# A change to a kernel

A Trainium2 kernel in raw Bass. Each change is traced through the code before it is run; then its result is given, and at the end why.

## The inputs

From the reference program:

~~~python
D_MODEL = 1024
BATCH = 1
SEQ = 1024
DEPTH = 1
DEC_BATCH = 8
DEC_SEQ = 8
PAST_LEN = 2048
PAGE_SIZE = 128
HEAD_DIM = 64
H_DIFF = 4
H_SB = 8
DIFF_W = H_DIFF * 2 * HEAD_DIM
SB_W = H_SB * HEAD_DIM
MIX_W = DIFF_W + SB_W
N_BUCKETS = 32
MAX_DISTANCE = 128
N_GROUPS = 4
EXPERTS_PER_GROUP = 4
TOP_K_INNER = 2
D_EXPERT = 256
Q_BLOCK = 128
NORM_EPS = 1e-6
SUBLN_EPS = 1e-5
kernel_name = 'hymba_diffattn_stickbreak_hmoe_step'
_drawn_inputs = setup_inputs
def setup_inputs(seed: int = 0) -> dict:
    key = jax.random.key(seed)
    ks = jax.random.split(key, 24)
    n_pages = PAST_LEN // PAGE_SIZE
    n_pool = (DEC_BATCH * n_pages * 5) // 4
    nrm = lambda k, s, sc: jax.random.normal(k, s, jnp.float32) * sc
    page_table = jax.random.permutation(ks[0], n_pool)[:DEC_BATCH * n_pages].reshape(DEC_BATCH, n_pages).astype(jnp.int32)
    return {
        'x_prompt': nrm(ks[1], (BATCH, SEQ, D_MODEL), 1.0),
        'x_sample': nrm(ks[2], (DEC_BATCH, DEC_SEQ, D_MODEL), 1.0),
        'cache_kv_diff': nrm(ks[3], (n_pool, PAGE_SIZE, DEPTH, 2, H_DIFF, 2 * HEAD_DIM), 1.0),
        'cache_kv_sb': nrm(ks[4], (n_pool, PAGE_SIZE, DEPTH, 2, H_SB, HEAD_DIM), 1.0),
        'page_table': page_table,
        'rel_bias': nrm(ks[5], (N_BUCKETS, H_DIFF), 0.5),
        'g_mix': 1.0 + nrm(ks[6], (DEPTH, D_MODEL), 0.02),
        'w_in': nrm(ks[7], (DEPTH, D_MODEL, 3 * MIX_W), D_MODEL ** -0.5),
        'lambda_q1': nrm(ks[8], (DEPTH, HEAD_DIM), 0.1),
        'lambda_k1': nrm(ks[9], (DEPTH, HEAD_DIM), 0.1),
        'lambda_q2': nrm(ks[10], (DEPTH, HEAD_DIM), 0.1),
        'lambda_k2': nrm(ks[11], (DEPTH, HEAD_DIM), 0.1),
        'subln_g': 1.0 + nrm(ks[12], (DEPTH, 2 * HEAD_DIM), 0.02),
        'w_out': nrm(ks[13], (DEPTH, MIX_W, D_MODEL), MIX_W ** -0.5),
        'g_ffn': 1.0 + nrm(ks[14], (DEPTH, D_MODEL), 0.02),
        'w_group': nrm(ks[15], (DEPTH, D_MODEL, N_GROUPS), D_MODEL ** -0.5),
        'b_group': nrm(ks[16], (DEPTH, N_GROUPS), 0.01),
        'w_erouter': nrm(ks[17], (DEPTH, D_MODEL, N_GROUPS, EXPERTS_PER_GROUP), D_MODEL ** -0.5),
        'b_erouter': nrm(ks[18], (DEPTH, N_GROUPS, EXPERTS_PER_GROUP), 0.01),
        'w_gate': nrm(ks[19], (DEPTH, N_GROUPS, EXPERTS_PER_GROUP, D_MODEL, D_EXPERT), D_MODEL ** -0.5),
        'w_up': nrm(ks[20], (DEPTH, N_GROUPS, EXPERTS_PER_GROUP, D_MODEL, D_EXPERT), D_MODEL ** -0.5),
        'w_down': nrm(ks[21], (DEPTH, N_GROUPS, EXPERTS_PER_GROUP, D_EXPERT, D_MODEL), D_EXPERT ** -0.5),
        'g_final': 1.0 + nrm(ks[22], (D_MODEL,), 0.02),
    }
def setup_inputs(seed=0):
    import zlib
    import numpy as np
    out = dict(_drawn_inputs(seed))
    spreads = {}
    factors = {'lambda_k1': 6.469,
     'lambda_q2': 6.595,
     'subln_g': 10.841,
     'b_group': 19.628,
     'b_erouter': 27.828,
     'g_final': 7.972,
     'g_ffn': 3.515}
    for name, (base, spread) in spreads.items():
        noise = np.random.default_rng([zlib.crc32(name.encode()), seed]).standard_normal(out[name].shape)
        drawn = base * np.exp(spread * noise) if base else spread * noise
        out[name] = __import__('jax').numpy.asarray(drawn.astype(out[name].dtype))
    for name, factor in factors.items():
        out[name] = (out[name] * factor).astype(out[name].dtype)
    return out
~~~

## The kernel

This version passes the check below. Parts that the changes do not touch are left out, as marked.

~~~python
import math
from contextlib import ExitStack
import numpy as np
import concourse.bass as bass
from concourse import mybir
from concourse.alu_op_type import AluOpType as ALU
ACT = mybir.ActivationFunctionType
AX = mybir.AxisListType
F32 = mybir.dt.float32
I32 = mybir.dt.int32
F32R = mybir.dt.float32r
D_MODEL = 1024
# ... lines 13 to 27 left out
P = 128
KC = D_MODEL // P
N_SAMPLE = DEC_BATCH * DEC_SEQ
PT = SEQ // P
TILES = PT + 1
# ... lines 33 to 41 left out
ROW_PLACES = 3
# ... lines 43 to 66 left out
    before, t.held = t.held, ExitStack()
    make(*args)
    before.close()
def clear_left(pool, t):
    for one in t.left:
        pool.sem_clear(one)
# ... lines 73 to 87 left out
def project(nc, t):
    with ExitStack() as ctx:
        sems = []
# ... lines 91 to 94 left out
        def sem(name):
            sems.append(t.held.enter_context(nc.semaphore(name)))
            return sems[-1]
# ... lines 98 to 114 left out
        g_T = sb("g_mix_T", [P, KC])
# ... lines 116 to 128 left out
        g_loaded = sem("g_mix_loaded")
        w_loaded = [sem(f"w_in_loaded{k}") for k in range(KC)]
        hi_done, lo_done = sem("xT_hi_done"), sem("xT_lo_done")
        squares, summed, across_sum = sem("squares_done"), sem("squares_summed_by_lane"), sem("squares_summed_across")
        means, rstd = sem("means_done"), sem("rstd_done")
# ... lines 134 to 141 left out
        w_view = t.w_in.rearrange("(k p) n -> k p n", p=P)
        assert all(t.uses.place[use] == n and use[0] == "keys" for n, use in enumerate(t.uses.order[0:AHEAD_PAGES]))
        tables = Tables(nc, ctx, sems, t, [row_ps[:, n, :] for n in range(2)], by_distance)
# ... lines 145 to 159 left out
        with nc.Block() as block:
            @block.sync
            def _(sp):
                def load_xT(n):
                    if n >= TILES:
                        return
                    if n >= XT_PLACES:
                        sp.wait_ge(lo_done, 2 * (n - XT_PLACES) + 2)
                        sp.wait_ge(squares, n - XT_PLACES + 1)
                    sp.dma_start(x_T[:, n % XT_PLACES, :, :], t.xT[n].rearrange("p (k c) -> p k c", c=P))\
# ... lines 170 to 240 left out
            def _(pool):
                for n in range(TILES):
                    pool.wait_ge(means, n + 1)
                    pool.tensor_tensor(ss[:, 1, n:n + 1], ss[:, 0, n:n + 1], t.neg_half[:, :], ALU.pow).then_inc(rstd, 1)
            @block.tensor
            def _(pe):
# ... lines 247 to 276 left out
                                                 start=(k == 0 and m == 0), stop=(k == KC - 1 and m == 2))
                        else:
                            at = slice(a * P, a * P + P)
                            pairs = ((hT_hi, w_hi), (hT_lo, w_hi), (hT_hi, w_lo)) if a < PT else ((hT_hi, w_hi), (hT_hi, w_lo))
                            for m, (h, w) in enumerate(pairs):
                                last = pe.matmul(pj_ps[:, n % PJ_BANKS, :], h[:, k, at], w[g % 2][:, k, :],
                                                 start=(k == 0 and m == 0), stop=(k == KC - 1 and m == len(pairs) - 1))
                    last.then_inc(pj_done, 1)
                def sum_across(n):
                    pe.wait_ge(summed, n + 1)
                    if n >= 2:
                        pe.wait_ge(means, n - 1)
                    pe.matmul(row_ps[:, n % 2, 0:1], diag[:, n * P:n * P + P], t.ones[:, 0:1], start=True, stop=True)\
                      .then_inc(across_sum, 1)
                def rstd_across(c):
                    c0, c1 = CHUNKS[c]
                    if c == 0:
                        pe.wait_ge(diag_done, TILES)
                    pe.matmul(row_ps[:, c % 2, 0:c1 - c0], t.ones[:, :], diag[:, c0:c1], start=True, stop=True)\
                      .then_inc(across, 1)
                for step in steps:
                    g, n, _ = step
                    product(step)
                    if g == 0 and n:
                        for tile in range(2) if n == 1 else (n,):
                            sum_across(tile)
                    for one in turned_after(step):
                        turn_k(one)
                    if number[step] >= last_of(0):
                        after = number[step] - last_of(0)
                        if after < len(CHUNKS):
                            rstd_across(after)
                        elif after < len(CHUNKS) + H_DIFF + 1:
                            tables.bias(pe, after - len(CHUNKS), row_kept)
# ... lines 311 to 317 stand in the diff
                    at, cols = slice(4 * half, 4 * half + 4), slice(n * P, n * P + live(n))
                    low = hT_lo[:, at, cols] if n < PT else hT_hi[:, at, PT * P + N_SAMPLE:PT * P + 2 * N_SAMPLE]
                    dve.tensor_tensor(low, x_T[:, n % XT_PLACES, at, 0:live(n)], hT_hi[:, at, cols].bitcast(F32),
                                      ALU.subtract).then_inc(lo_done, 1)
                def low_w(g, k):
                    dve.wait_ge(w_hi_done, g * KC + k + 1)
                    dve.scalar_tensor_tensor(w_lo[g % 2][:, k, :], w_raw[:, k, :], g_T[:, k:k + 1],
                                             w_hi[g % 2][:, k, :].bitcast(F32), ALU.mult, ALU.subtract)\
                       .then_inc(w_lo_done, 1)
                def keep_turned(step):
                    n, m = turned[step], staged[step]
                    dve.wait_ge(tr_done, n + 1)
                    if m >= 3:
                        dve.wait_ge(qkT_stored[m % 3], 16 * (m // 3))
                    scale, cols = HEAD ** -0.5 if GROUPS[step[0]][1] == "q" else 1.0, 4 * live(step[1])
                    dve.tensor_scalar_mul(qkT[:, m % 3, 0:cols], tr_ps[:, n % 3, 0:cols], scale).then_inc(tr_kept, 1)
                def fold_rows(step):
                    n, r = number[step], in_rows[step]
                    high, low = slice(0, N_SAMPLE), slice(N_SAMPLE, 2 * N_SAMPLE)
                    dve.wait_ge(pj_done, n + 1)
                    if step[0] == 0:
                        dve.wait_ge(rstd, PT + 1)
                    dve.tensor_scalar_mul(low_rows[step[0] > 0], pj_ps[low, n % PJ_BANKS, :], ss[low, 1, PT:PT + 1]).then_inc(low_taken, 1)
                    row_free(dve, r)
                    dve.wait_ge(rows_kept, r)
                    dve.wait_ge(low_taken, folded.index(step) + 1)
                    dve.scalar_tensor_tensor(proj[high, r % 3, :], pj_ps[high, n % PJ_BANKS, :], ss[high, 1, PT:PT + 1], low_rows[step[0] > 0],
                                             ALU.mult, ALU.add).then_inc(rows_kept, 1)
                def keep_columns(step):
                    n, m = number[step], staged[step]
                    c0, c1 = CHUNKS[step[2]]
                    dve.wait_ge(pj_done, n + 1)
                    dve.wait_ge(row_kept, len(CHUNKS))
                    if m >= 3:
                        dve.wait_ge(qkT_stored[m % 3], 16 * (m // 3))
                    dve.tensor_tensor(qkT[:, m % 3, 0:c1 - c0], pj_ps[:, n % PJ_BANKS, 0:c1 - c0], rstd_row[:, c0:c1],
                                      ALU.mult).then_inc(cols_kept, 1)
                def sum_squares(n):
                    dve.wait_ge(squares, n + 1)
                    dve.tensor_reduce(diag[:, n * P:n * P + P], rstd_row[:, 0:D_MODEL].rearrange("p (k c) -> p c k", c=P),
                                      axis=AX.X, op=ALU.add).then_inc(summed, 1)
                def mean_square(n):
                    dve.wait_ge(across_sum, n + 1)
                    dve.tensor_scalar(ss[:, 0, n:n + 1], row_ps[:, n % 2, 0:1], 1.0 / D_MODEL, NORM_EPS, ALU.mult, ALU.add)\
# ... lines 362 to 367 stand in the diff
                        low_x(k - 2)
                sum_squares(0)
                sum_squares(1)
                for step in steps:
                    g, n, _ = step
                    at = number[step] - number[of_group[g][0]]
                    if g == 0 and n >= 2:
                        mean_square(n)
                    if g == 0 and n + 2 < TILES:
                        low_x(2 * n + 4)
                        low_x(2 * n + 5)
                        sum_squares(n + 2)
                    for one in turned_after(step):
                        keep_turned(one)
                    if step == steps[0]:
                        mean_square(0)
                        mean_square(1)
                    if step in in_cols:
                        keep_columns(step)
                    if step in folded:
                        fold_rows(step)
                    if at < KC and g + 1 < len(GROUPS):
                        low_w(g + 1, at)
                    if step == of_group[0][-1]:
                        tables.widen(dve)
                    after = number[step] - last_of(0) - len(CHUNKS)
                    if 0 <= after < H_DIFF + 1:
                        tables.keep(dve, after)
                    if g == 2 and at == 1:
# ... lines 397 to 404 stand in the diff
                    act.activation(hT_hi[:, 4 * half:4 * half + 4, n * P:n * P + live(n)],
                                   x_T[:, n % XT_PLACES, 4 * half:4 * half + 4, 0:live(n)], ACT.Copy).then_inc(hi_done, 1)
                def square(n):
                    if n:
                        act.wait_ge(summed, n)
                    act.activation(rstd_row[:, 0:D_MODEL], x_T[:, n % XT_PLACES, :, :].rearrange("p k c -> p (k c)"),
                                   ACT.Square).then_inc(squares, 1)
                def high_w(g, k):
                    act.wait_ge(w_loaded[k], 16 * (g + 1))
                    if g >= 2 and k == 0:
                        act.wait_ge(pj_done, last_of(g - 2))
                    act.activation(w_hi[g % 2][:, k, :], w_raw[:, k, :], ACT.Copy, scale=g_T[:, k:k + 1])\
                       .then_inc(w_hi_done, 1)
                def keep_rows(step):
                    n, r = number[step], in_rows[step]
                    tile = step[1]
                    act.wait_ge(pj_done, n + 1)
                    if step[0] == 0:
                        act.wait_ge(rstd, tile + 1)
                    row_free(act, r)
                    if r and by_row[r - 1] in folded:
                        act.wait_ge(rows_kept, r)
                    act.activation(proj[:, r % 3, :], pj_ps[:, n % PJ_BANKS, :], ACT.Copy, scale=ss[:, 1, tile:tile + 1])\
                       .then_inc(rows_kept, 1)
                def diagonal(n):
                    act.activation(diag[:, n * P:n * P + P], t.ident[:, :], ACT.Copy, scale=ss[:, 1, n:n + 1])\
                       .then_inc(diag_done, 1)
                def keep_across(c):
                    c0, c1 = CHUNKS[c]
                    act.wait_ge(across, c + 1)
# ... lines 435 to 443 stand in the diff
                        high_x(k - 2)
                act.wait_ge(warm, 1)
                square(0)
                square(1)
                for step in steps:
                    g, n, _ = step
                    at = number[step] - number[of_group[g][0]]
                    if g == 0 and n + 2 < TILES:
                        high_x(2 * n + 4)
                        high_x(2 * n + 5)
                        square(n + 2)
                    if g == 1 and at < len(CHUNKS):
                        keep_across(at)
                    if step in in_rows and step not in folded:
                        keep_rows(step)
                    if g == 0:
                        if n == PT:
                            act.wait_ge(rstd, PT + 1)
                        diagonal(n)
                    if at < KC and g + 1 < len(GROUPS):
                        high_w(g + 1, at)
                    if g == 1 and at == len(CHUNKS) + 1:
                        tables.exps_of_sums(act)
        t.proj_stores = [(rows_stored[u], 16 * len(row_stores[u])) for u in range(3)] + \
            [(qkT_stored[u], 16 * len(range(u, len(staged), 3))) for u in range(3)] + \
            [(v_stored[u], 16 * len(v_stores[u])) for u in range(3)]
        t.left = sems
def table_places(nc, ctx, t):
    def keep(name, shape, dt=F32):
        return ctx.enter_context(nc.sbuf_tensor(name, shape, dt))
    t.q_heads = keep("sample_q_by_head", [P, DEC_BATCH, BLOCKS, 2, DEC_SEQ])
    t.near_dec = keep("near_bias_sample", [P, 2, PAGE + DEC_SEQ])
    t.neg_lambda = keep("neg_lambda", [P, 1])
    t.row_factor = keep("row_factor", [P, 1])
    t.sub_g = keep("sub_g", [P, 1])
    t.pages = keep("page_ids", [1, DEC_BATCH * N_PAGES], I32)
class Tables:
    def __init__(self, nc, ctx, sems, t, banks, by_distance):
        def sb(name, shape, dt=F32):
            return ctx.enter_context(nc.sbuf_tensor(name, shape, dt))
        def sem(name):
            sems.append(t.held.enter_context(nc.semaphore(name)))
            return sems[-1]
# ... lines 487 to 502 left out
    def loads(self, sp):
# ... lines 504 to 507 left out
        sp.dma_start(self.rb[0:N_BUCKETS, 0:H_DIFF], t.rel_bias).then_inc(self.rb_loaded, 16)
        for n, v in enumerate((t.lambda_q1, t.lambda_k1, t.lambda_q2, t.lambda_k2)):
            sp.dma_start(self.lam_in[:, n, :], v.partition_broadcast(P)).then_inc(self.lam_loaded, 16)
        sp.dma_start(self.g_in[:, :], t.subln_g.rearrange("(p a) -> p a", a=1)).then_inc(self.lam_loaded, 16)
        sp.dma_start(self.halves[:, :], t.half_map).then_inc(self.lam_loaded, 16)
        sp.dma_start(t.pages[:, :], t.page_table.rearrange("(a s) n -> a (s n)", a=1)).then_inc(self.pages_loaded, 16)
# ... lines 514 to 708 left out
class PageUses:
    def __init__(self):
# ... lines 711 to 720 left out
        for k in range(BLOCKS):
            self.add(("w_out", None, None, k), n % PAGE_PLACES, held, turns)
# ... lines 723 to 743 left out
def load_page(sp, t, use):
    name, kind, it, s = use
    place = t.uses.place[use]
    for e in range(PAIR):
        page = t.page_ids.of(name, it * PAIR + e, page_at(kind, s))
        src = ((t.cache_kT_d, t.cache_kT_s) if name == "keys" else (t.cache_v_d, t.cache_v_s))[kind]
# ... lines 750 to 752 left out
    kind, it = turn // TURNS, turn % TURNS
    for e in range(PAIR):
        at = SEQ + (it * PAIR + e) * DEC_SEQ
        sp.dma_start(t.new_v[0:DEC_SEQ, turn % 2, e, :, :], (t.new_kvd, t.new_kvs)[kind][at:at + DEC_SEQ, HALF_W:2 * HALF_W])\
          .then_inc(t.new_v_loaded[turn % 2], 16)
def attention(nc, t, kind):
    with ExitStack() as ctx:
        sems = []
# ... lines 761 to 764 left out
        def sem(name):
            sems.append(t.held.enter_context(nc.semaphore(f"{name}_{kind}")))
            return sems[-1]
# ... lines 768 to 865 left out
        with nc.Block() as block:
            @block.sync
            def _(sp):
                def load_next(*step):
                    for use in pages_of_step(kind, step):
# ... lines 871 to 873 left out
                        if after[0] == "w_out":
# ... lines 875 to 877 left out
                def load_w_out(k, place):
                    sp.dma_start(t.w_out_raw(k), t.w_out[k * P:(k + 1) * P, :]).then_inc(t.w_out_loaded[k], 16)
# ... lines 880 to 943 left out
            def _(pool):
# ... lines 945 to 948 left out
                def rstd(it, i):
# ... lines 950 to 956 left out
                if kind == DIFF:
                    for it in range(TURNS):
                        for i in range(PT):
                            rstd(it, i)
# ... lines 961 to 1352 left out
        if kind == STICK:
            sems += t.page_loaded + t.qk_loaded + t.v_loaded + t.oT_stored + [t.near_stick_loaded]
            sems += t.new_v_loaded + [t.new_kT_loaded]
            sems += t.rows_stored + t.qkT_stored + t.v_stored
        t.left = sems
# ... lines 1358 to 1369 left out
def mix_out(nc, t):
    with ExitStack() as ctx:
        sems = []
# ... lines 1373 to 1376 left out
        def sem(name):
            sems.append(t.held.enter_context(nc.semaphore(name)))
            return sems[-1]
# ... lines 1380 to 1387 left out
        g_T = sb("g_ffn_T", [P, KC])
# ... lines 1389 to 1394 left out
        xT = sb("x1T_tile", [P, KC, P])
# ... lines 1396 to 1406 left out
        r_loaded, g_loaded = sem("routers_loaded"), sem("g_ffn_row_loaded")
# ... lines 1408 to 1414 left out
        squares, rstd_step, rstd, h_done = sem("squares2_done"), sem("rstd2_step"), sem("rstd2_done"), sem("h2_done")
# ... lines 1416 to 1418 left out
        step, sums, roots = sem("sample_step"), sem("sample_sums"), sem("sample_roots")
# ... lines 1420 to 1431 left out
        with nc.Block() as block:
            @block.sync
            def _(sp):
# ... lines 1435 to 1450 left out
                with nc.allow_non_contiguous_dma(reason="routers by rows of 4 and 16 columns"):
# ... lines 1452 to 1455 left out
                    sp.dma_start(g_T[:, :], t.g_ffn.rearrange("(k p) -> p k", p=P)).then_inc(r_loaded, 16)
                sp.dma_start(b_route[:, 0:N_GROUPS], t.b_group.partition_broadcast(P)).then_inc(r_loaded, 16)
                sp.dma_start(b_route[:, N_GROUPS:N_LOGITS], t.b_erouter.partition_broadcast(P)).then_inc(r_loaded, 16)
                sp.dma_start(g_row[:, :], t.g_ffn.partition_broadcast(P)).then_inc(g_loaded, 16)
# ... lines 1460 to 1472 left out
            def _(pe):
# ... lines 1474 to 1508 left out
                def route_parts(n):
# ... lines 1510 to 1514 left out
                    for k0 in range(0, KC, GROUPS_OF_K):
                        for j in range(GROUPS_OF_K):
                            last = pe.matmul(parts_ps[ROUTE_COLS * j:ROUTE_COLS * (j + 1), 0:P],
                                             w_route[:, k0 + j, :], xT[:, k0 + j, :],
# ... lines 1519 to 1545 left out
            def _(dve):
# ... lines 1547 to 1553 left out
                def residual(n, c):
                    m = 2 * n + c
                    cols = slice(c * BANK, (c + 1) * BANK)
                    if c == 0:
                        dve.wait_ge(x_loaded[n % 2], 16 * (n // 2 + 1))
                        if n >= 2:
                            dve.wait_ge(x1_stored[n % 2], 16 * (n // 2))
                            dve.wait_ge(h_done, n - 1)
                            dve.wait_ge(squares, n - 1)
# ... lines 1563 to 1566 left out
                def keep_logits(n):
                    dve.wait_ge(lg_done, n + 1)
                    dve.wait_ge(rstd, n + 1)
                    dve.scalar_tensor_tensor(t.logits[:, n, :], lg_ps[:, 0:N_LOGITS], ss[:, n % 2, 2:3], b_route[:, :],
                                             ALU.mult, ALU.add).then_inc(lg_kept, 1)
                def h_rows(n):
                    if n == 0:
                        dve.wait_ge(g_loaded, 16)
                    dve.wait_ge(rstd, n + 1)
# ... lines 1576 to 1601 left out
                def sample_norms():
                    dve.wait_ge(roots, 1)
# ... lines 1604 to 1624 left out
                for k in range(KC):
                    dve.tensor_scalar_mul(w_route[:, k, 0:N_LOGITS], w_rows[:, k, :], g_T[:, k:k + 1]).then_inc(route_ready, 1)
# ... lines 1627 to 1644 left out
            def _(pool):
                clear_left(pool, t)
                pool.memset(zero_y, 0.0).then_inc(zeroed, 1)
                for n in range(TILES):
                    u = n % 2
                    pool.wait_ge(squares, n + 1)
# ... lines 1651 to 1656 left out
                    pool.tensor_tensor(ss[:, u, 2:3], ss[:, u, 1:2], t.neg_half[:, :], ALU.pow).then_inc(rstd, 1)
            @block.scalar
            def _(act):
# ... lines 1660 to 1670 left out
                def square_sum(n):
                    act.wait_ge(x1_done, 2 * n + 2)
                    if n:
                        act.wait_ge(squares, n)
                    if n >= 2:
                        act.wait_ge(rstd_step, n - 1)
                    act.activation(square, x1[:, n % 2, :], ACT.Square, accum_out=ss[:, n % 2, 0:1])\
                       .then_inc(squares, 1)
                def keep_turned(n):
                    for half in range(2):
# ... lines 1681 to 1683 left out
                        act.activation(xT[:, 4 * half:4 * half + 4, :], xT_ps[:, half, :], ACT.Copy).then_inc(xT_kept, 1)
# ... lines 1685 to 1694 left out
                for n in range(TILES):
# ... lines 1696 to 1700 left out
                    if n == 4:
                        act.wait_ge(step, COPIED + 1)
                        act.activation(s_rms[:, :], s_rms[:, :], ACT.Sqrt).then_inc(roots, 1)
                keep_turned(LAST)
                keep_parts(LAST)
        t.left = sems + t.w_out_loaded + t.oT_loaded
# ... lines 1707 to 1711 left out
    t.before = keep("before_less_one", [P, P])
# ... lines 1713 to 1725 left out
def expert_places(nc, ctx, t):
# ... lines 1727 to 1741 left out
    t.x1_loaded = [ctx.enter_context(nc.semaphore(f"x1_loaded{n}")) for n in range(TILES)]
    t.g_final_loaded = ctx.enter_context(nc.semaphore("g_final_loaded"))
    t.w_ahead = [ctx.enter_context(nc.semaphore(f"expert_ahead{n}")) for n in range(W_AHEAD)]
    t.added = ctx.enter_context(nc.semaphore("expert_rows_added"))
    t.rows_loaded = [ctx.enter_context(nc.semaphore(f"slot_rows_loaded{n}")) for n in range(ROW_PLACES)]
# ... lines 1747 to 1753 left out
def gather_rows(pool, t, tile):
    pool.indirect_dma_start(t.slot_rows[:, tile % ROW_PLACES, :], None, t.h2[:, :],
                            bass.IndirectOffsetOnAxis(ap=t.slot_tok[:, tile:tile + 1], axis=0))\
        .then_inc(t.rows_loaded[tile % ROW_PLACES], 16)
def route(nc, t):
    with ExitStack() as ctx:
        sems = []
        def sb(name, shape, dt=F32):
            return ctx.enter_context(nc.sbuf_tensor(name, shape, dt))
        def sem(name):
            sems.append(t.held.enter_context(nc.semaphore(name)))
            return sems[-1]
        G, J, E = N_GROUPS, PER_GROUP, N_EXPERTS
# ... lines 1767 to 1773 left out
        one = sb("one_hot", [P, 2, TILES, J])
# ... lines 1775 to 1817 left out
        with nc.Block() as block:
            @block.vector
            def _(dve):
# ... lines 1821 to 1844 left out
                first_max(el[:, :, :], top[:, 0, :, :], one[:, 0, :, :])
                link(dve.scalar_tensor_tensor(el[:, :, :], one[:, 0, :, :], NEG, el[:, :, :], ALU.mult, ALU.add))
                link(dve.tensor_reduce(top[:, 1, :, :], el[:, :, :], axis=AX.X, op=ALU.max))
                first_max(el[:, :, :], top[:, 1, :, :], one[:, 1, :, :])
                link(dve.tensor_tensor(top[:, 2, :, :], top[:, 1, :, :], top[:, 0, :, :], ALU.subtract))
                t.n_wdiff = done[0]
                for k in range(TOP_K):
                    link(dve.tensor_tensor(hot[:, k, :, :, :], wide(one[:, k, :, :].unsqueeze(2), S4),
# ... lines 1853 to 1989 left out
        t.left = sems + [t.route_loaded]
def load_final_inputs(engine, t):
    engine.dma_start(t.g_final_row, t.g_final.partition_broadcast(P)).then_inc(t.g_final_loaded, 16)
    for n in range(TILES):
        engine.dma_start(t.x1_rows[:, n, :], t.x1[n * P:(n + 1) * P, :]).then_inc(t.x1_loaded[n], 16)
def experts(nc, t):
    with ExitStack() as ctx:
        sems = []
# ... lines 1998 to 2001 left out
        def sem(name):
            sems.append(t.held.enter_context(nc.semaphore(name)))
            return sems[-1]
        class TileCount:
            def __init__(self, name, per):
                self.sem, self.per = sem(name), per
            def reached(self, engine, tile, k=0):
                if tile >= 0:
                    engine.wait_ge(self.sem, tile * self.per + k + 1)
        w_gu, w_dn, rows, rows_loaded = t.w_gu, t.w_dn, t.slot_rows, t.rows_loaded
        gu_split = t.gu_split
        xT = sb("slot_rows_T", [P, 2, 2, KC, P], F32R)
        gate = sb("silu_gate", [P, 2, D_EXPERT])
        act_rows = sb("expert_act", [P, 2, D_EXPERT])
        aT = sb("expert_act_T", [P, 2, FK, P])
        y = sb("expert_out", [P, 2, D_MODEL])
        gu_ps = ps("gate_up_ps", [P, 2, GU])
        xT_ps = ps("slot_rows_T_ps", [P, 2, BANK])
        aT_ps = ps("act_T_ps", [P, BANK])
        y_ps = ps("expert_out_ps", [P, 2, BANK])
        gu_loaded = [sem(f"w_gate_up_loaded{n}") for n in range(W_PLACES)]
        dn_loaded = [sem(f"w_down_loaded{n}") for n in range(W_PLACES)]
        xT_done, xT_hi, xT_kept = TileCount("xT_in_psum", 2), TileCount("xT_hi_kept", 2), TileCount("xT_kept", 2)
        gu_hi, gu_lo = TileCount("w_gate_up_hi", 2), TileCount("w_gate_up_lo", 2)
        gu_done, silu = TileCount("gate_up_in_psum", 1), TileCount("silu_done", 1)
        a_done, aT_done = TileCount("act_done", 1), TileCount("aT_in_psum", 1)
        aT_kept = TileCount("aT_kept", 1)
        y_done = TileCount("y_in_psum", 2)
        y_kept = [TileCount("y_half0_kept", 1), TileCount("y_half1_kept", 1)]
        whole_T = y[:, 1, :].rearrange("p (k c) -> p k c", c=P)
        used_after_norm = len(sems)
        x, g_row = t.x1_rows, t.g_final_row
        ss = sb("sum_squares3", [P, 3, TILES])
        eps = sb("norm_eps", [P, 2])
        out_stored = sem("out_stored")
# ... lines 2037 to 2042 stand in the diff
        def place(engine, tile):
            return engine.value_load(t.tile_place[0:1, tile:tile + 1], min_val=0, max_val=W_PLACES - 1)
        PRODUCTS = ((0, 0), (1, 0), (0, 1))
        with nc.Block() as block:
            @block.sync
            def _(sp):
                for tile in range(MOE_TILES):
                    e = sp.value_load(t.tile_expert[0:1, tile:tile + 1], min_val=0, max_val=N_EXPERTS - 1)
                    load = sp.value_load(t.tile_load[0:1, tile:tile + 1], min_val=0, max_val=1)
                    at = place(sp, tile)
                    if tile < W_AHEAD:
                        sp.wait_ge(t.w_ahead[tile], 48)
                    gu_lo.reached(sp, tile - W_PLACES, 1)
                    if tile == W_PLACES:
                        gu_done.reached(sp, 0)
                    own_wait(sp, t)
                    for n, w in enumerate((t.w_gate, t.w_up)):
                        sp.dma_start(w_gu[:, bass.ds(at, 1), n, :, :].rearrange("p a k n -> p (a k) n"),
                                     w[bass.ds(e, 1), :, :].rearrange("e (p k) n -> p (e k) n", p=P),
                                     cond=load).then_inc(gu_loaded[tile % W_PLACES], 16)
                    y_done.reached(sp, tile - W_PLACES, 1)
                    own_wait(sp, t)
                    sp.dma_start(w_dn[:, bass.ds(at, 1), :, :].rearrange("p a k n -> p (a k) n"),
                                 t.w_down[bass.ds(e, 1), :, :].rearrange("e (k p) n -> p (e k) n", p=P),
                                 cond=load).then_inc(dn_loaded[tile % W_PLACES], 16)
                wanted = sp.value_load(t.adds_wanted[0:1, 0:1], min_val=16 * N_EXPERTS, max_val=16 * MOE_TILES)
                sp.wait_ge(t.added, wanted)
                load_final_inputs(sp, t)
                for n in range(TILES):
                    sp.wait_ge(normed, n + 1)
                    sp.dma_start(t.y[n * P:n * P + live(n), :], x[0:live(n), n, :]).then_inc(out_stored, 16)
                sp.wait_ge(out_stored, 16 * TILES)
            @block.gpsimd
            def _(pool):
                for tile in range(1, ROW_PLACES):
                    gather_rows(pool, t, tile)
                pool.memset(eps[:, 0:1], NORM_EPS).then_inc(eps_ready, 1)
                clear_left(pool, t)
                def add_rows(tile):
                    for c in range(2):
                        y_kept[c].reached(pool, tile)
                    if tile:
                        pool.wait_ge(t.added, 16 * tile)
                    pool.indirect_dma_start(t.x1[:, :], bass.IndirectOffsetOnAxis(ap=t.slot_out[:, tile:tile + 1], axis=0),
                                            y[:, tile % 2, :], None, compute_op=ALU.add).then_inc(t.added, 16)
                behind = ROW_PLACES + 2
                for tile in range(ROW_PLACES, MOE_TILES + behind):
                    if tile < MOE_TILES:
                        xT_done.reached(pool, tile - ROW_PLACES, 1)
                        gather_rows(pool, t, tile)
                    if tile >= behind:
# ... lines 2094 to 2100 stand in the diff
                def turn_rows(tile):
                    pe.wait_ge(rows_loaded[tile % ROW_PLACES], 16 * (tile // ROW_PLACES) + 16)
                    for half in range(2):
                        xT_kept.reached(pe, tile - 1, half)
                        for k in range(4):
                            last = pe.transpose(xT_ps[:, half, k * P:(k + 1) * P],
                                                rows[:, tile % ROW_PLACES, (4 * half + k) * P:(4 * half + k + 1) * P],
                                                t.ident[:, :])
                        last.then_inc(xT_done.sem, 1)
                def gate_up(tile):
                    u = tile % 2
                    if tile == 0:
                        pe.wait_ge(t.w_ahead[0], 48)
                        for k in range(KC):
                            if k % 4 == 0:
                                xT_hi.reached(pe, 0, k // 4)
                            last = pe.matmul(gu_ps[:, 0, :].rearrange("p (c n) -> p c n", c=2), whole_T[:, k, :],
                                             w_gu[:, place_ahead(0), :, k, :], start=(k == 0), stop=(k == KC - 1))
                        last.then_inc(gu_done.sem, 1)
                        return
                    xT_kept.reached(pe, tile, 1)
                    a_done.reached(pe, tile - 2)
                    for k in range(KC):
                        if k % 4 == 0:
                            gu_lo.reached(pe, tile, k // 4)
                        for m, (a, b) in enumerate(PRODUCTS):
                            last = pe.matmul(gu_ps[:, u, :], xT[:, u, a, k, :], gu_split[:, u, b, k, :],
                                             start=(k == 0 and m == 0), stop=(k == KC - 1 and m == 2))
                    last.then_inc(gu_done.sem, 1)
                def turn_act(tile):
                    u = tile % 2
                    a_done.reached(pe, tile)
                    aT_kept.reached(pe, tile - 1)
# ... lines 2134 to 2163 left out
            def _(dve):
# ... lines 2165 to 2173 left out
                def split_rows(tile):
                    for half in range(2):
                        at, u = slice(4 * half, 4 * half + 4), tile % 2
                        xT_hi.reached(dve, tile, half)
                        dve.tensor_tensor(xT[:, u, 1, at, :], xT_ps[:, half, :].rearrange("p (k c) -> p k c", c=P),
                                          xT[:, u, 0, at, :].bitcast(F32), ALU.subtract).then_inc(xT_kept.sem, 1)
# ... lines 2180 to 2185 left out
                def keep_y(tile):
                    u = tile % 2
                    y_done.reached(dve, tile, 1)
                    if tile >= 2:
                        dve.wait_ge(t.added, 16 * (tile - 1))
# ... lines 2191 to 2204 left out
                for m, (n0, n1) in enumerate(NORMS):
                    dve.wait_ge(roots, m + 2)
                    dve.reciprocal(ss[:, 2, n0:n1], ss[:, 1, n0:n1]).then_inc(rstd, 1)
                    dve.wait_ge(rstd, m + 1)
                    for n in range(n0, n1):
                        dve.scalar_tensor_tensor(x[:, n, :], x[:, n, :], ss[:, 2, n:n + 1], g_row, ALU.mult, ALU.mult)\
                           .then_inc(normed, 1)
            @block.scalar
            def _(act):
# ... lines 2214 to 2224 left out
                def split_rows(tile):
                    u = tile % 2
                    for half in range(2):
# ... lines 2228 to 2230 left out
                        act.activation(xT[:, u, 0, at, :] if tile else whole_T[:, at, :],
# ... lines 2232 to 2242 left out
                    act.activation(aT[:, u, :, :], aT_ps[:, 0:FK * P].rearrange("p (k c) -> p k c", c=P), ACT.Copy)\
                       .then_inc(aT_kept.sem, 1)
                def keep_y(tile):
                    u = tile % 2
                    y_done.reached(act, tile, 0)
                    if tile >= 2:
                        act.wait_ge(t.added, 16 * (tile - 1))
                    act.activation(y[:, u, 0:BANK], y_ps[:, 0, :], ACT.Copy, scale=t.slot_gate[:, tile:tile + 1])\
                       .then_inc(y_kept[0].sem, 1)
                act.sem_inc(gu_hi.sem, gu_hi.per)
                split_rows(0)
                for tile in range(MOE_TILES):
                    if tile + 1 < MOE_TILES:
                        split_gu(tile + 1)
                    swish(tile)
                    if tile + 1 == MOE_TILES:
                        act.wait_ge(eps_ready, 1)
                        act.activation(eps[:, 1:2], eps[:, 0:1], ACT.Sqrt).then_inc(roots, 1)
                    if tile + 1 < MOE_TILES:
                        split_rows(tile + 1)
                    keep_act(tile)
                    if tile:
                        keep_y(tile - 1)
                keep_y(MOE_TILES - 1)
                for m, (n0, n1) in enumerate(NORMS):
                    for n in range(n0, n1):
                        act.wait_ge(t.x1_loaded[n], 16)
                        if n:
                            act.wait_ge(squares, n)
                        act.activation(t.square3, x[:, n, :], ACT.Square, accum_out=ss[:, 0, n:n + 1]).then_inc(squares, 1)
                    act.wait_ge(squares, n1)
                    act.activation(ss[:, 1, n0:n1], ss[:, 0, n0:n1], ACT.Sqrt, scale=1.0 / D_MODEL, bias=eps[:, 0:1])\
                       .then_inc(roots, 1)
# ... lines 2276 to 2282 stand in the diff
    ratio = np.maximum(n, 1).astype(np.float32) / np.float32(exact)
    large = exact + (np.log(ratio) / np.float32(math.log(MAX_DISTANCE / exact)) * np.float32(N_BUCKETS - exact))\
        .astype(np.int32)
    return np.where(n < exact, n, np.minimum(large, N_BUCKETS - 1))
def host_constants():
    n = 2 * P - 1 - np.arange(DIST)
    table = np.zeros((N_BUCKETS + 2, DIST), np.float32)
    seen = n >= 0
    table[buckets_of(np.maximum(n, 0))[seen], np.arange(DIST)[seen]] += 1
    table[N_BUCKETS - 1, seen] -= 1
    table[N_BUCKETS, n < 0] = NEG
    table[N_BUCKETS + 1, n <= 0] = NEG
    mask_rows = np.zeros((2, H_DIFF + 1), np.float32)
    mask_rows[0, :H_DIFF] = 1
    mask_rows[1, H_DIFF] = 1
    half = np.arange(P) // DEC_SEQ % 2
    half_map = np.stack([1 - half, half], 1).astype(np.float32)
    rank = np.tile(np.arange(N_GROUPS, 0, -1, dtype=np.float32), (TILES, 1))
    spare = np.zeros((P, TILES), np.float32)
    spare[N_SAMPLE:, PT] = N_SLOTS + np.arange(N_SAMPLE, P)
    before = np.triu(np.ones((P, P), np.float32), 1) - 1
    token = (np.arange(TILES)[None] * P + np.arange(P)[:, None] + 1).astype(np.float32)
    more = {"rank_const": rank, "spare_const": spare,
            "before_const": before, "token_const": token,
# ... lines 2307 to 2313 stand in the diff
def step_kernel(nc, t):
    def scratch(name, shape, dt=F32):
        return nc.dram_tensor(name, shape, dt).ap()
    t.qT = scratch("scratch_qT", (P, BLOCKS, ALL))
    t.kT = scratch("scratch_kT", (P, BLOCKS, ALL))
    t.v_by_head = scratch("scratch_v", (2, KIND_BLOCKS, P, PT, P))
    t.oT = scratch("scratch_oT", (P, BLOCKS, ALL))
    t.bias_dram = scratch("scratch_bias", (H_DIFF + 1, P, DIST))
    t.near_dram = scratch("scratch_near", (H_DIFF, P, NEAR))
    t.x1 = scratch("scratch_x1", (ALL + P, D_MODEL))
    t.h2 = scratch("scratch_h2", (ALL, D_MODEL))
    t.held, t.left = ExitStack(), []
    with ExitStack() as ctx:
        constants(nc, ctx, t)
        t.logits = ctx.enter_context(nc.sbuf_tensor("logits", [P, TILES, N_LOGITS], F32))
        with ExitStack() as att:
            table_places(nc, att, t)
            with ExitStack() as ahead:
                page_places(nc, ahead, t, "pages_ahead")
                t.pages_ahead = t.page_rows
            t.uses = PageUses()
            t.page_loaded = [att.enter_context(nc.semaphore(f"page_loaded{n}")) for n in range(PAGE_PLACES)]
            t.rows_stored = [att.enter_context(nc.semaphore(f"rows_stored{u}")) for u in range(3)]
            t.v_stored = [att.enter_context(nc.semaphore(f"v_by_head_stored{u}")) for u in range(3)]
            t.qkT_stored = [att.enter_context(nc.semaphore(f"qkT_stored{u}")) for u in range(3)]
            stage(t, project, nc, t)
            page_places(nc, att, t, "pages")
            t.sample_o = att.enter_context(nc.sbuf_tensor("sample_o", [P, DEC_BATCH, P], F32))
            t.head_oT = att.enter_context(nc.sbuf_tensor("head_oT", [P, 2, SEQ], F32))
            t.oT_tiles = att.enter_context(nc.sbuf_tensor("oT_tiles", [P, O_PLACES, FAR_BLOCKS, P], F32))
            t.oT_loaded = [ctx.enter_context(nc.semaphore(f"oT_loaded{u}")) for u in range(O_PLACES)]
            t.w_out_raw = lambda k: t.page_rows[:, t.uses.place["w_out", None, None, k], :, :, :].rearrange("p e b n -> p (e b n)")
            taken = {t.uses.place["w_out", None, None, k] for k in range(BLOCKS)}
            t.free_rows = [n for n in range(PAGE_PLACES) if n not in taken]
            t.w_out_loaded = [att.enter_context(nc.semaphore(f"w_out_loaded{k}")) for k in range(BLOCKS)]
            with ExitStack() as heads:
                head_places(nc, heads, t)
                stage(t, attention, nc, t, DIFF)
                stage(t, attention, nc, t, STICK)
            route_constants(nc, ctx, t)
            stage(t, mix_out, nc, t)
        expert_places(nc, ctx, t)
        with ExitStack() as parts:
            t.gu_split = parts.enter_context(nc.sbuf_tensor("w_gate_up_split", [P, 2, 2, KC, GU], F32R))
            stage(t, route, nc, t)
            stage(t, experts, nc, t)
        t.held.close()
def kernel(**inputs):
    import concourse.bacc as bacc
    from types import SimpleNamespace
    from concourse.bass_utils import run_bass_kernel_spmd
    a = {k: np.asarray(v) for k, v in inputs.items()}
    n_pool = a["cache_kv_diff"].shape[0]
    host = host_constants()
    x_sample = a["x_sample"].reshape(N_SAMPLE, D_MODEL)
    host["x"] = np.concatenate([a["x_prompt"].reshape(SEQ, D_MODEL), x_sample, x_sample])
    host["xT"] = host["x"].reshape(TILES, P, KC, P).transpose(0, 3, 2, 1).reshape(TILES, P, KC * P)
    for name, cache in (("d", a["cache_kv_diff"]), ("s", a["cache_kv_sb"])):
        cache = cache.reshape(n_pool, PAGE, 2, KIND_BLOCKS, P)
        host["cache_kT_" + name] = cache[:, :, 0].transpose(0, 3, 2, 1).reshape(n_pool, P, HALF_W)
        host["cache_v_" + name] = cache[:, :, 1].reshape(n_pool, PAGE, HALF_W)
    host["w_erouter"] = a["w_erouter"][0].reshape(D_MODEL, N_EXPERTS)
    host["b_erouter"] = a["b_erouter"][0].reshape(N_EXPERTS)
    for name in ("w_gate", "w_up"):
        host[name] = a[name][0].reshape(N_EXPERTS, D_MODEL, D_EXPERT)
# ... lines 2379 to 2385 stand in the diff
    arrays, dram = {}, {}
    for name in INPUTS:
        arrays[f"in_{name}"] = np.ascontiguousarray(host[name])
        dram[name] = nc.dram_tensor(f"in_{name}", host[name].shape, mybir.dt.from_np(host[name].dtype),
                                    kind="ExternalInput").ap()
    for name in OUTPUTS:
        dram[name] = nc.dram_tensor(f"out_{name}", (ALL, D_MODEL), F32, kind="ExternalOutput").ap()
    step_kernel(nc, SimpleNamespace(**dram))
    r = run_bass_kernel_spmd(nc, [arrays], core_ids=[0]).results[0]
    def rows(name, *shape):
        out = r[f"out_{name}"]
        return out[0:SEQ].reshape(1, SEQ, *shape), out[SEQ:SEQ + N_SAMPLE].reshape(DEC_BATCH, DEC_SEQ, *shape)
    y_p, y_s = rows("y", D_MODEL)
    kvd_p, kvd_s = rows("new_kvd", 1, 2, H_DIFF, 2 * HEAD)
    kvs_p, kvs_s = rows("new_kvs", 1, 2, H_SB, HEAD)
    return y_p, y_s, kvd_p, kvs_p, kvd_s, kvs_s
~~~

## The check

Each version is built for the chip and then run in the instruction-level simulator with its race detector on. The run must end, and the outputs must be finite and agree with the reference within bounds. A version can fail by a data race, a semaphore race, a deadlock, NaN or inf, wrong values, a read of memory that it has not written, or a refusal by the build. The simulator fills memory that was never written with NaN and refuses most reads of bytes that still belong to an earlier tile.

## Change 1, to the kernel above

~~~diff
--- before.py
+++ after.py
@@ -311,7 +311,6 @@
             @block.vector
             def _(dve):
                 tables.zeros(dve)
-                dve.wait_ge(g_loaded, 16)
                 def low_x(m):
                     n, half = m // 2, m % 2
                     dve.wait_ge(hi_done, m + 1)
@@ -362,6 +361,7 @@
                        .then_inc(means, 1)
                 low_x(0)
                 low_x(1)
+                dve.wait_ge(g_loaded, 16)
                 for k in range(KC):
                     low_w(0, k)
                     if k in (4, 5):
@@ -397,8 +397,7 @@
                         tables.rest(dve)
             @block.scalar
             def _(act):
-                with nc.allow_non_contiguous_dma(reason="one small vector"):
-                    act.dma_start(g_T[:, :], t.g_mix.rearrange("(k p) -> p k", p=P)).then_inc(g_loaded, 16)
+                act.dma_start(g_T[:, :], t.g_mix_T).then_inc(g_loaded, 16)
                 def high_x(m):
                     n, half = m // 2, m % 2
                     act.wait_ge(xT_loaded[n % XT_PLACES], 16 * (n // XT_PLACES + 1))
@@ -435,9 +434,9 @@
                     act.activation(rstd_row[:, c0:c1], row_ps[:, c % 2, 0:c1 - c0], ACT.Copy, scale=HEAD ** -0.5)\
                        .then_inc(row_kept, 1)
                 act.activation(rstd_row[:, 0:1], t.neg_half[:, :], ACT.Copy).then_inc(warm, 1)
-                act.wait_ge(g_loaded, 16)
                 high_x(0)
                 high_x(1)
+                act.wait_ge(g_loaded, 16)
                 for k in range(KC):
                     high_w(0, k)
                     if k in (4, 5):
@@ -2037,6 +2036,7 @@
         squares, eps_ready, roots = sem("squares3_done"), sem("norm_eps_ready"), sem("roots3_done")
         rstd, normed = sem("rstd3_done"), sem("out_done")
         NORMS = ((0, 1), (1, 3), (3, 5), (5, 7), (7, TILES))
+        passed_by_norm = [squares, roots, rstd, eps_ready] + t.x1_loaded
         passed_by_all = sems[0:used_after_norm] + t.w_ahead + t.x1_stored + t.h_stored + [t.g_final_loaded]
         def live(n):
             return P if n < PT else N_SAMPLE
@@ -2094,7 +2094,10 @@
                         add_rows(tile - behind)
                 pool.wait_ge(t.added, 16 * MOE_TILES)
                 pool.wait_ge(normed, 1)
-                for one in passed_by_all:
+                for one in passed_by_all + rows_loaded + [t.added]:
+                    pool.sem_clear(one)
+                pool.wait_ge(normed, TILES)
+                for one in passed_by_norm:
                     pool.sem_clear(one)
             @block.tensor
             def _(pe):
@@ -2276,7 +2279,7 @@
         with nc.Block() as block:
             @block.gpsimd
             def _(pool):
-                for one in [one for one in sems if one not in passed_by_all] + t.rows_loaded + t.x1_loaded + [t.added]:
+                for one in [one for one in sems if one not in passed_by_all + passed_by_norm]:
                     pool.sem_clear(one)
 def buckets_of(n):
     exact = N_BUCKETS // 2
@@ -2307,7 +2310,7 @@
             "sum_map": np.tile(np.eye(COL_TILE, dtype=np.float32), (P // COL_TILE, 1)),
             "column_const": np.arange(P, dtype=np.float32)}
     return more | {"bucket_table": table, "mask_rows": mask_rows, "half_map": half_map, "eye": np.eye(P, dtype=np.float32)}
-INPUTS = ["x", "xT", "cache_kT_d", "cache_v_d", "cache_kT_s", "cache_v_s", "page_table", "rel_bias", "g_mix", "w_in", "lambda_q1", "lambda_k1", "lambda_q2",
+INPUTS = ["x", "xT", "cache_kT_d", "cache_v_d", "cache_kT_s", "cache_v_s", "page_table", "rel_bias", "g_mix_T", "w_in", "lambda_q1", "lambda_k1", "lambda_q2",
           "lambda_k2", "subln_g", "w_out", "g_ffn", "w_group", "b_group", "w_erouter", "b_erouter", "w_gate", "w_up",
           "w_down", "g_final", "eye", "bucket_table", "mask_rows", "half_map", "rank_const", "column_const", "spare_const", "before_const", "token_const", "sum_map"]
 OUTPUTS = ["y", "new_kvd", "new_kvs"]
@@ -2379,7 +2382,8 @@
     host["w_down"] = a["w_down"][0].reshape(N_EXPERTS, D_EXPERT, D_MODEL)
     for name in ("page_table", "rel_bias", "g_final"):
         host[name] = a[name]
-    for name in ("g_mix", "w_in", "lambda_q1", "lambda_k1", "lambda_q2", "lambda_k2", "subln_g", "w_out", "g_ffn",
+    host["g_mix_T"] = a["g_mix"][0].reshape(KC, P).T
+    for name in ("w_in", "lambda_q1", "lambda_k1", "lambda_q2", "lambda_k2", "subln_g", "w_out", "g_ffn",
                  "w_group", "b_group"):
         host[name] = a[name][0]
     nc = bacc.Bacc("TRN2", target_bir_lowering=False, num_devices=1)
~~~

### Trace

1. The diff, hunk by hunk.
- Hunks 1 and 2: in `project`, the VectorE `dve.wait_ge(g_loaded, 16)` moves from before all `low_x` calls to after `low_x(0)` and `low_x(1)`.
- Hunk 3: the ScalarE DMA into `g_T` [128, 8] reads `t.g_mix_T` in place of a rearranged `t.g_mix`.
- Hunk 4: the ScalarE wait on `g_loaded` moves behind `high_x(0)` and `high_x(1)`.
- Hunk 5: a new list `passed_by_norm` holds `squares`, `roots`, `rstd`, `eps_ready` and `t.x1_loaded`.
- Hunk 6: GpSimd clears `rows_loaded` and `t.added` after `normed` reaches 1, then waits for `normed >= TILES` (9) and clears `passed_by_norm`.
- Hunk 7: the trailing block clears only what remains of `sems`.
- Hunks 8 and 9: the input `g_mix` becomes `g_mix_T`, built on the host.

2. Layout of the new input. `a["g_mix"]` is (1, 1024), so `a["g_mix"][0].reshape(KC, P).T` is (128, 8), with element [p, k] equal to g[128k + p]. The old view `"(k p) -> p k", p=P` puts g[128k + p] at [p, k] too. `np.ascontiguousarray(host[name])` turns the transpose into real row order, and the dram tensor takes `host[name].shape`, which is (128, 8). Source and destination agree in shape and both are float32. A partition's row is now 8 adjacent floats, or 32 bytes, so removing the permission for a non-contiguous DMA loses nothing. The values in `g_T` are unchanged.

3. Names. `INPUTS` contains `"g_mix_T"`, `host["g_mix_T"]` is set before the loop over `INPUTS`, and `SimpleNamespace(**dram)` makes `t.g_mix_T`. `g_mix` is gone from both `INPUTS` and the host loop, so no KeyError arises there. Does something else read `t.g_mix`? The printed lines have only the replaced DMA. The gain vectors `t.g_ffn` and `t.g_final` remain.

4. VectorE reads of `g_T`. The only printed reader on that engine is `low_w`, through `g_T[:, k:k + 1]`. The new order is `tables.zeros`, `low_x(0)`, `low_x(1)`, wait, then `low_w(0, 0)`. `low_x(0)` waits `hi_done >= 1` and reads `x_T` and `hT_hi`; `low_x(1)` waits for 2. Neither touches `g_T`. Every later `low_w(g + 1, at)` follows the wait on the same queue, so no VectorE read of the gain comes before its landing.

5. ScalarE reads of `g_T`. `high_w` takes `scale=g_T[:, k:k + 1]`. `high_x(0)` and `high_x(1)` wait on `xT_loaded[0] >= 16`, copy halves 0 and 1 of tile 0, and use no gain. Then comes the wait, and then `high_w(0, 0)`. The Trainium skill's DMA page says that only the full 16 means all data has landed; both engines test for exactly 16, and one DMA increments this semaphore, so no other DMA can fill the count.

6. Did the early wait also order something else? On VectorE it followed `tables.zeros` and preceded only the halves of x. The ScalarE DMA is the first printed instruction of its body, so observing its completion carried no other ScalarE work. The warm activation stood before the old ScalarE wait and still stands before it. `high_x` has its own wait for its input, and tile 0 writes `hT_hi` for the first time. Nothing depended on the older place.

7. Could the new places wait in a circle? `high_x(0)` needs only the sync load of x. For `n < XT_PLACES`, `load_xT` waits on neither `lo_done` nor `squares`, so tile 0 loads freely. VectorE then gets `hi_done` 1 and 2. The gain DMA was issued before any of this. There is no cycle.

8. Clearing `t.added` after `normed >= 1`: can a wait on it still be outstanding? Sync waits `t.added >= wanted`, then calls `load_final_inputs`, which feeds `x1_loaded[0]`. ScalarE waits for that, performs the square, then the root increments `roots` to 2. VectorE waits `roots >= 2` before the first `normed`. So the sync wait is behind `normed` 1. ScalarE's `keep_y(MOE_TILES - 1)` stands before its norm loop, hence before `roots` 2. VectorE's `keep_y` waits serve the expert tiles. Its calls are in unprinted lines 2191 to 2204, so their exact order is not seen, but the printed norm loop comes after those lines. GpSimd has passed `t.added >= 16 * MOE_TILES`, which counts every row addition, so no increment follows the clear.

9. Clearing `rows_loaded` at the same point. The printed waiter is TensorE in `turn_rows`, and the writers are `gather_rows`. The rows of tile `MOE_TILES - 1` must be turned before its products, its `y_kept`, and its `add_rows`; GpSimd itself waits on both `y_kept` counts and then on all additions. The TensorE waits therefore lie behind the clear. The gathers' increments have all landed, because each place's last wait asks for its cumulative total. `rows_loaded` is the local list from `t.slot_rows, t.rows_loaded`, so the list sum is valid.

10. The second group needs `normed >= 9`. `NORMS` is (0,1), (1,3), (3,5), (5,7), (7,9): 1 + 2 + 2 + 2 + 2 = 9 increments, so the wait can be met. `normed` comes after `used_after_norm`, so the first clear list does not hold it, and neither does `passed_by_norm`. It keeps its value, and sync's `normed >= n + 1` waits remain valid.

11. Each of those semaphores in turn.
- `roots`: one increment from the eps root plus five; VectorE's waits run 2, 3, 4, 5, 6. The last precedes the last group's `normed`.
- `rstd`: VectorE waits 1 through 5, the last before `normed` 8 and 9; the reciprocals that increment it are awaited there.
- `squares`: ScalarE waits up to 9 before the last root, which VectorE awaits as `roots >= 6`.
- `eps_ready`: ScalarE waits before the eps root, the first `roots` increment; GpSimd made the increment itself.
- `x1_loaded`: ScalarE waits 16 for every n from 0 to 8 before the square, all behind `roots` 6, and each has a single DMA of 16.
All increments and waits therefore precede the clears by a chain through `normed` 9.

12. Does the norm still need anything in the first clear? The printed norm loops use `x1_loaded`, `squares`, `roots`, `rstd`, `normed` and `out_stored`, none of which is cleared at `normed` 1. `g_final_loaded` was cleared there already; its wait would stand in unprinted VectorE lines.

13. The trailing block. With both lists excluded, `sems` leaves `normed` and `out_stored`. Sync finishes with `out_stored >= 16 * TILES` inside the first block. `t.rows_loaded`, `t.x1_loaded` and `t.added` left this list and each appears once in an earlier clear. Nothing is left uncleared or cleared twice.

14. Weighing. No buffer grows, no new operand form reaches an engine, and both moved waits still precede every printed gain read. The riskiest new access is the clear of `t.x1_loaded`, `squares` and `roots` inside the running block; `pool.wait_ge(normed, TILES)` closes it, since the final `normed` follows VectorE's `roots >= 6`. What remains is the unprinted VectorE and TensorE lines. The forecast is a pass.

Verdict before the run: it passes the check (chance of passing: 90 in 100).

### Result

The version failed with a semaphore race.

~~~text
SemaphoreRace: Pool (I-22630) drains, which waits for semaphore $132  to reach 160, the software DGE's count for the DMAs it queued on it, but the semaphore is at 0 after being decremented or cleared by Pool (I-17360) without a dma_reset: on hardware Pool is still waiting (dma_reset the semaphore before clearing it).
~~~

## Trying a fix

The message says that Pool's drain, I-22630, waits for $132 to hold 160, the count of ten DMAs that Pool queued, while Pool's clear I-17360 has set it to 0. Pool queues two kinds of DMA on printed lines of `experts`: `gather_rows` on `rows_loaded` and the row additions on `t.added`. `t.added` ends at `16 * MOE_TILES`, at least 256 since `wanted` has minimum `16 * N_EXPERTS`, so $132 is likely one `rows_loaded` place. The new first list clears both kinds inside the block, before Pool's drain, likely the one at its end. Passed waits do not satisfy that drain. The counts must survive it, so both kinds return to the trailing block, where they passed before. `t.x1_loaded` is fed by sync and can stay in `passed_by_norm`.

~~~diff
--- before.py
+++ after.py
@@ -2095,5 +2095,5 @@
                 pool.wait_ge(t.added, 16 * MOE_TILES)
                 pool.wait_ge(normed, 1)
-                for one in passed_by_all + rows_loaded + [t.added]:
+                for one in passed_by_all:
                     pool.sem_clear(one)
                 pool.wait_ge(normed, TILES)
@@ -2280,5 +2280,5 @@
             @block.gpsimd
             def _(pool):
-                for one in [one for one in sems if one not in passed_by_all + passed_by_norm]:
+                for one in [one for one in sems if one not in passed_by_all + passed_by_norm] + t.rows_loaded + [t.added]:
                     pool.sem_clear(one)
 def buckets_of(n):
~~~

The first block's drain now finds every Pool DMA count intact, and the trailing block clears `rows_loaded` and `t.added` as in the version that passed. Each is still cleared once. The remaining new clears are of compute semaphores and of `t.x1_loaded`, whose DMAs come from sync; all their waits lie behind `normed` 9. The risk is a second fault in those clears or in the moved gain waits, hidden by the first; it looks small. Chance of passing: 92 in 100.

The patched version passed the check.

The failure and this pass together show that `rows_loaded` and `t.added` cannot both be cleared at the early place without a Pool drain or a `dma_reset` before the clears, and the pass shows that the kept clears of `passed_by_norm` stand there. Both sets moved together, so no run shows by itself that `t.added` needed to move; the message does not give the name of $132, nor does a run show which drain complained, and the try's end of the block is a guess. The patched version was not run on a chip. It cures the fault and gives up only those early clears.

## Why change 1 failed

The rule comes from the message: a semaphore that counts DMAs queued by Pool on the software DGE must keep its count until Pool's drain has seen it, unless a `dma_reset` comes before the clear. Before the change, the first block cleared neither Pool-fed set. Both were cleared in the following block, likely after the drain that closes the first.

By the message, hardware would still be waiting.

The trace in hindsight. Step 9 went wrong, and by the same rule so did step 8 for `t.added`. Step 9 rested on "The rows of tile `MOE_TILES - 1` must be turned before its products" and "The gathers' increments have all landed". Both hold, but they cover only explicit waits and increments. The drain's wait on the software DGE's own count was never considered.

The printed code marked the place: `gather_rows` and `add_rows` issue from `pool`, whereas `x1_loaded` is fed through `load_final_inputs(sp, t)`. Besides what was left of `sems`, the old code kept the two Pool-fed sets and `x1_loaded` for the trailing block. Asking which queue increments each moved semaphore would have separated them.

Step 13 treated the move between blocks as bookkeeping, and step 14 named `x1_loaded`, `squares` and `roots` as the riskiest clears, though the patched version leaves those in place and passes. Steps 2 and 10, on the layout of `g_mix_T` and the sum of nine `normed` increments, hold.

To carry over. When a semaphore clear moves earlier, check which queue's DMAs increment that semaphore. For DMAs issued from Pool, the next Pool drain still expects their full count, so landed data and finished explicit waits do not make the clear safe without a Pool drain or a `dma_reset` before it.
